# A change to a kernel

A Trainium2 kernel in Tile. Each change is traced through the code before it is run; then its result is given, and at the end why.

## The inputs

From the reference program:

~~~python
D_MODEL = 2048
BATCH = 1
SEQ = 256
DEPTH = 2
N_A_LAYERS = DEPTH // 2
N_B_LAYERS = DEPTH - N_A_LAYERS
RMS_EPS = 1e-6
ROPE_BASE = 10000.0
RET_HEADS = 8
RET_QK_DIM = D_MODEL // RET_HEADS
RET_V_DIM = 2 * D_MODEL // RET_HEADS
RET_CHUNK = 128
MLA_HEADS = D_MODEL // 128
MLA_NOPE_DIM = 128
MLA_ROPE_DIM = 64
MLA_V_DIM = 128
MLA_KV_RANK = 512
MLA_Q_RANK = 3 * MLA_KV_RANK
ATTN_BLOCK = 128
D_FF = 4 * D_MODEL
kernel_name = "yoco_retention_mla_hybrid"
_drawn_inputs = setup_inputs
def setup_inputs(seed: int = 0) -> dict:
    key = jax.random.key(seed)
    ks = jax.random.split(key, 24)
    f32 = jnp.float32
    out_gain = (2.0 * DEPTH) ** -0.5
    def w(k, shape, fan_in, gain=1.0):
        return jax.random.normal(k, shape, f32) * (gain * fan_in ** -0.5)
    def g(k, shape):
        return 1.0 + 0.02 * jax.random.normal(k, shape, f32)
    nA, nB = N_A_LAYERS, N_B_LAYERS
    ret_in_width = 2 * RET_HEADS * RET_QK_DIM + 2 * RET_HEADS * RET_V_DIM
    x = jax.random.normal(ks[0], (BATCH, SEQ, D_MODEL), f32)
    offset = jax.random.randint(ks[1], (BATCH, 1), 0, 1024, dtype=jnp.int32)
    positions = offset + jnp.arange(SEQ, dtype=jnp.int32)[None, :]
    return {
        "x": x,
        "positions": positions,
        "norm_mix": g(ks[2], (DEPTH, D_MODEL)),
        "norm_mlp": g(ks[3], (DEPTH, D_MODEL)),
        "ret_w_in": w(ks[4], (nA, D_MODEL, ret_in_width), D_MODEL),
        "ret_w_out": w(ks[5], (nA, RET_HEADS * RET_V_DIM, D_MODEL), RET_HEADS * RET_V_DIM, out_gain),
        "kv_norm_in": g(ks[6], (D_MODEL,)),
        "mla_w_kv_down": w(ks[7], (D_MODEL, MLA_KV_RANK + MLA_ROPE_DIM), D_MODEL),
        "mla_kv_norm": g(ks[8], (MLA_KV_RANK,)),
        "mla_w_kv_up": w(ks[9], (MLA_KV_RANK, MLA_HEADS * (MLA_NOPE_DIM + MLA_V_DIM)), MLA_KV_RANK),
        "mla_k_nope_norm": g(ks[10], (MLA_NOPE_DIM,)),
        "mla_k_pe_norm": g(ks[11], (MLA_ROPE_DIM,)),
        "mla_w_dq": w(ks[12], (nB, D_MODEL, MLA_Q_RANK), D_MODEL),
        "mla_q_norm": g(ks[13], (nB, MLA_Q_RANK)),
        "mla_w_uq": w(ks[14], (nB, MLA_Q_RANK, MLA_HEADS * (MLA_NOPE_DIM + MLA_ROPE_DIM)), MLA_Q_RANK),
        "mla_q_nope_norm": g(ks[15], (nB, MLA_NOPE_DIM)),
        "mla_q_pe_norm": g(ks[16], (nB, MLA_ROPE_DIM)),
        "mla_w_o": w(ks[17], (nB, MLA_HEADS * MLA_V_DIM, D_MODEL), MLA_HEADS * MLA_V_DIM, out_gain),
        "mlp_w1": w(ks[18], (DEPTH, D_MODEL, D_FF), D_MODEL),
        "mlp_w2": w(ks[19], (DEPTH, D_FF, D_MODEL), D_FF, out_gain),
    }
def setup_inputs(seed=0):
    import zlib
    import numpy as np
    out = dict(_drawn_inputs(seed))
    spreads = {}
    factors = {'norm_mix': 4.4,
     'norm_mlp': 3.551,
     'kv_norm_in': 8.0,
     'mla_kv_norm': 8.0,
     'mla_k_nope_norm': 8.0,
     'mla_k_pe_norm': 8.0,
     'mla_q_norm': 8.0,
     'mla_q_nope_norm': 8.0,
     'mla_q_pe_norm': 8.0}
    for name, (base, spread) in spreads.items():
        noise = np.random.default_rng([zlib.crc32(name.encode()), seed]).standard_normal(out[name].shape)
        drawn = base * np.exp(spread * noise) if base else spread * noise
        out[name] = jnp.asarray(drawn.astype(out[name].dtype))
    for name, factor in factors.items():
        out[name] = (out[name] * factor).astype(out[name].dtype)
    return out
~~~

## The kernel

This version passes the check below. Parts that the changes do not touch are left out, as marked.

~~~python
import itertools
import math
from contextlib import ExitStack
import numpy as np
import concourse.bass as bass
import concourse.tile as tile
from concourse import mybir
from concourse._compat import with_exitstack
F32 = mybir.dt.float32
F32R = mybir.dt.float32r
BF16 = mybir.dt.bfloat16
I32 = mybir.dt.int32
AF = mybir.ActivationFunctionType
ALU = mybir.AluOpType
AX = mybir.AxisListType
PSUM = bass.MemoryType.PSUM
P = 128
NT = 2
S = NT * P
D = 2048
KD = D // P
NB = 4
EPS = 1e-6
RH, RDK, RDV = 8, 256, 512
NOPE, ROPE, MV, KVR, QR = 128, 64, 128, 512, 1536
KV_NBS, Q_NB = (320, 256), 384
GROUPS = (4, 4, 4, 4)
SEVEN = (3, 5, 7)
PI = math.pi
G_MIX0, G_MLP0, G_KV, G_MIX1, G_MLP1 = 0, 16, 32, 48, 64
G_CKV, G_CQ, G_KN, G_QN, G_ALL = 80, 84, 96, 97, 98
C_INVR, C_INVM, C_MASK, C_ID, C_ALL = 0, 128, 160, 544, 672
MAGIC = 1.5 * 2.0**23
MAGIC_HI = 1.5 * 2.0**35
# ... lines 35 to 39 left out
@with_exitstack
def yoco(ctx: ExitStack, tc: tile.TileContext, a):
    nc = tc.nc
    pool = ctx.enter_context(tc.tile_pool(name="sb", bufs=1))
    psum = ctx.enter_context(tc.tile_pool(name="ps", bufs=1, space=PSUM))
    def f2k(shape, name, dtype=F32):
        return pool.tile([P, *shape], dtype, tag="f2k", bufs=14, name=name)
    def small(w, name):
        return pool.tile([P, w], F32, tag="small", bufs=36, name=name)
    def shaped(t, shape):
        v = t[:, : math.prod(shape)]
        return v.rearrange("p (a b) -> p a b", a=shape[0]) if len(shape) == 2 else v
    def bank(tag, shape, name):
        t = psum.tile([P, 512], F32, tag=tag, bufs=4 if tag == "acc" else 2, name=name)
        return shaped(t, shape)
    def two_banks(name):
        return psum.tile([P, 2, 512], F32, tag="at", bufs=1, name=name)
    def act_tile(name, dtype=F32R):
        return pool.tile([P, 2, 2, S], dtype, tag="act", bufs=24, name=name)
    queue = []
    clock, count = [0], itertools.count()
    def later(n, fn):
        queue.append((clock[0] + n, next(count), fn))
    def run_first():
        i = min(range(len(queue)), key=lambda i: queue[i][:2])
        due, _, fn = queue.pop(i)
        fn()
    def tick():
        clock[0] += 1
        while queue and min(q[0] for q in queue) <= clock[0]:
            run_first()
    def need(items, n):
        while len(items) < n:
            run_first()
    gains = pool.tile([P, G_ALL], F32, name="gains")
    cst = pool.tile([P, C_ALL], F32, name="cst")
    pos_i = pool.tile([P, NT], I32, name="pos_i")
    gpe = pool.tile([P, 2 * ROPE], F32, name="gpe")
    nc.scalar.dma_start(gains, a["gains"])
    ident = cst[:, C_ID : C_ID + P]
    mask = cst[:, C_MASK : C_MASK + 3 * P]
    neg_half = pool.tile([P, 16], F32, name="neg_half")
    nc.gpsimd.memset(neg_half, -0.5)
    warm = small(1, "warm")
    nc.scalar.copy(warm, neg_half[:, 0:1])
    nc.gpsimd.dma_start(pos_i, a["pos"])
    nc.gpsimd.dma_start(cst[:, :C_MASK], a["cst"][:, :C_MASK])
    dram = ctx.enter_context(tc.tile_pool(name="dr", bufs=1, space=bass.MemoryType.DRAM))
    x_home = [[dram.tile([P, 512], F32, name=f"xh_{t}_{b}") for b in range(NB)] for t in range(NT)]
    x = [[None] * NB for t in range(NT)]
    def x_tiles(home, name):
        for b in range(NB):
            both = act_tile(f"x_{name}{b}", F32)
            for t in range(NT):
                x[t][b] = both[:, t].rearrange("p i s -> p (i s)")
                nc.gpsimd.dma_start(x[t][b], home(t, b))
    def gain(col):
        return gains[:, col : col + 1]
    def rstd(total, n, w, name):
        m = small(w, f"{name}_m")
        nc.gpsimd.tensor_scalar(m, total, 1.0 / n, EPS, op0=ALU.mult, op1=ALU.add)
        r = small(w, f"{name}_r")
        nc.gpsimd.tensor_tensor(r, m, neg_half[:, :w], op=ALU.pow)
        return r
    def rstds(total, sizes, name):
        w = total.free_size()
        m, r = small(w, f"{name}_m"), small(w, f"{name}_r")
        view = m.rearrange("p (t i h) -> p t i h", t=NT, i=len(sizes))
        for i, n in enumerate(sizes):
            nc.vector.tensor_scalar(view[:, :, i], total[:, :, i], 1.0 / n, EPS, op0=ALU.mult, op1=ALU.add)
        nc.gpsimd.tensor_tensor(r, m, neg_half[:, :w], op=ALU.pow)
        return r.rearrange("p (t i h) -> p t i h", t=NT, i=len(sizes))
    def square_sum(src, acc, name):
        junk = pool.tile([P, 512], BF16, tag="junk", bufs=2, name=f"{name}_sq")
        nc.scalar.activation(junk[:, : src.free_size()], src, AF.Square, accum_out=acc)
    def split(h, l, src, scale=None):
        if scale is None:
            nc.scalar.copy(h, src)
            nc.vector.tensor_tensor(l, src, h.bitcast(F32), op=ALU.subtract)
        else:
            nc.scalar.activation(h, src, AF.Copy, scale=scale)
            nc.vector.scalar_tensor_tensor(
                l, src, scale, h.bitcast(F32), op0=ALU.mult, op1=ALU.subtract
            )
    def split_act(v, src, scales=(None, None)):
        if scales == (None, None):
            split(v[:, :, 0], v[:, :, 1], src)
        else:
            for j in range(2):
                split(v[:, j, 0], v[:, j, 1], src[:, j], scales[j])
    def transposed(srcs, name):
        tp = bank("tp", [2, S], name)
        for j in range(2):
            for t in range(NT):
                nc.tensor.transpose(tp[:, j, t * P : (t + 1) * P], srcs(t, j), ident)
        return tp
    def stream(w, chunk, cols, name, use, done=None, before=None):
        raw = pool.tile([P, 2048], F32, tag="raw", bufs=3, name=f"{name}_raw")
# ... lines 138 to 140 left out
        for half in range(2):
            wh = pool.tile([P, 1024], F32R, tag="wh", bufs=5, name=f"{name}_wh{half}")
            wl = pool.tile([P, 1024], F32R, tag="wl", bufs=5, name=f"{name}_wl{half}")
# ... lines 144 to 159 left out
        tick()
    def piece(w, chunk, acc, act, g, nk, nb, name, before=None, done=None):
        if before is None:
            need(act, 2 * g + 2)
        def use(half, wh, wl):
            for j in range(2):
                k = g * 4 + half * 2 + j
# ... lines 167 to 175 left out
        )
    def gemm_t(w, chunk0, act, nk, name, done):
        acc = accs(512, name)
        n = nk // 8
        for g in range(n):
            need(act, 4 * g + 4)
            def use(half, wh, wl):
                for j in range(4):
                    k = g * 8 + half * 4 + j
                    a = act[k // 2][:, k % 2]
                    for f in range(2):
                        cols = slice(j * 256 + f * P, j * 256 + (f + 1) * P)
                        def low():
                            nc.tensor.matmul(acc[f][:, 0:S], wl[:, cols], a[:, 0], start=False, stop=False)
                        if k > 0:
                            low()
                        nc.tensor.matmul(
                            acc[f], wh[:, cols], a.rearrange("p i s -> p (i s)"), start=k == 0, stop=k == nk - 1
                        )
                        if k == 0:
                            low()
            stream(w, chunk0 + g, 2048, f"{name}{g}", use, (lambda: done(acc)) if g == n - 1 else None)
    def quad(w, chunk, x, mm, name):
        raw = pool.tile([P, 2048], F32, tag="raw", bufs=3, name=f"{name}_raw")
        nc.sync.dma_start(raw, w[chunk])
        v, more = x
        def a(t, k):
            return [v[:, k, i, t * P : (t + 1) * P] for i in range(2)]
        def s(n):
            return [more[:, n // 2, i, n % 2 * P : (n % 2 + 1) * P] for i in range(2)]
        def parts(src, n, part):
            wh = pool.tile([P, 1024], F32R, tag="wh", bufs=5, name=f"{name}_wh{part}")
            wl = pool.tile([P, 1024], F32R, tag="wl", bufs=5, name=f"{name}_wl{part}")
            split(wh[:, : n * 512], wl[:, : n * 512], src)
            return [[i[:, j * 512 : (j + 1) * 512] for i in (wh, wl)] for j in range(n)]
        if more is None:
            b11, b22 = parts(raw[:, 0:1024], 2, 0)
            mm("c11", a(0, 0), b11)
            mm("c21", a(1, 0), b11)
            mm("c12", a(0, 1), b22)
            mm("c22", a(1, 1), b22)
            b12, b21 = parts(raw[:, 1024:], 2, 1)
            mm("c12", a(0, 0), b12)
            mm("c22", a(1, 0), b12)
            mm("c11", a(0, 1), b21)
            mm("c21", a(1, 1), b21)
            return
        b11, b22 = parts(raw[:, 0:1024], 2, 0)
        u = [pool.tile([P, 2, 512], F32, tag="us", bufs=2, name=f"{name}_u{i}") for i in range(2)]
        nc.vector.tensor_tensor(
            u[0], raw[:, 0:1024].rearrange("p (i n) -> p i n", i=2),
            raw[:, 1024:1536].unsqueeze(1).to_broadcast([P, 2, 512]), op=ALU.add,
        )
        nc.vector.tensor_tensor(u[1][:, 0], u[0][:, 0], raw[:, 512:1024], op=ALU.add)
        nc.vector.tensor_tensor(u[1][:, 1], u[1][:, 0], raw[:, 1536:], op=ALU.add)
        mm("p1", a(0, 0), b11)
        mm("c12", s(3), b22)
        (b21,) = parts(raw[:, 1536:], 1, 1)
        mm("c11", a(0, 1), b21)
        u2, u4 = parts(u[1].rearrange("p i n -> p (i n)"), 2, 2)
        mm("c21", a(1, 1), u4)
        mm("p6", s(2), u2)
        u1, u3 = parts(u[0].rearrange("p i n -> p (i n)"), 2, 3)
        mm("p5", s(1), u1)
        mm("p7", s(0), u3)
    def gemm_pair(w, chunk0, act, kinds, name, done):
        made = {}
        total, count = {}, {}
        for seven in kinds:
            for key in ("c11", "c12", "c21"):
                total[key] = total.get(key, 0) + (1 if seven else 2)
            for key in ("p1", "p5", "p6", "p7") if seven else ("c22", "c22"):
                total[key] = total.get(key, 0) + 1
        def get(key):
            if key not in made:
                if key in ("p6", "p7"):
                    both = two_banks(f"{name}_p67")
                    made["p6"], made["p7"] = both[:, 0], both[:, 1]
                else:
                    made[key] = bank("tp" if key[0] == "p" else "acc", [512], f"{name}_{key}")
            return made[key]
        def mm(key, lhs, rhs):
            dst, n = get(key), count.get(key, 0)
            count[key] = n + 1
            (ah, al), (bh, bl) = lhs, rhs
            nc.tensor.matmul(dst, ah, bh, start=n == 0, stop=False)
            nc.tensor.matmul(dst, ah, bl, start=False, stop=False)
            nc.tensor.matmul(dst, al, bh, start=False, stop=n == total[key] - 1)
        for i in range(len(kinds)):
            need(act, i + 1)
            quad(w, chunk0 + i, act[i], mm, f"{name}{i}")
            if i == len(kinds) - 1:
                queue.append((clock[0] + 1, -1, lambda: pair_out(made, name, done)))
            tick()
    def pair_out(c, name, done):
        o = {}
        for key in ("c22", "c12", "c11", "c21", "p1", "p5"):
            o[key] = f2k([512], f"{name}_{key}")
            nc.scalar.copy(o[key], c[key])
        v, u = (f2k([512], f"{name}_{i}") for i in "vu")
        nc.vector.tensor_tensor(v, c["p6"], o["p1"], op=ALU.add)
        nc.vector.tensor_tensor(u, c["p7"], v, op=ALU.add)
        def rest():
            nc.vector.tensor_tensor(v, o["p5"], v, op=ALU.subtract)
            nc.vector.tensor_tensor(o["p5"], o["p5"], u, op=ALU.subtract)
            done([[(o["c11"], o["p1"]), (o["c12"], v)], [(o["c21"], u), (o["c22"], o["p5"])]])
        later(1, rest)
    def summed(c):
        for row in c:
            for block in row:
                nc.vector.tensor_tensor(block[0], block[0], block[1], op=ALU.add)
        return [[block[0] for block in row] for row in c]
    def with_sums(blocks, name):
        blocks = blocks.rearrange("p j (t n) -> p (j t) n", t=NT)
        sums = f2k([4, P], f"{name}_sum")
        nc.vector.tensor_tensor(sums[:, 0:2], blocks[:, 0:2], blocks[:, 1:4:2], op=ALU.subtract)
        nc.vector.tensor_tensor(sums[:, 2], sums[:, 1], blocks[:, 0], op=ALU.subtract)
        nc.vector.tensor_tensor(sums[:, 3], blocks[:, 2], sums[:, 2], op=ALU.add)
        more = act_tile(f"{name}_more")
        split_act(more, sums.rearrange("p (j t) n -> p j (t n)", j=2))
        return more
    def accs(nb, name):
        return [bank("acc", [nb], f"{name}_acc{t}") for t in range(NT)]
    def gemm(w, chunk0, act, nk, nb, name, done, before=None):
        acc = accs(nb, name)
        n = nk // 4
        for g in range(n - 1):
            piece(w, chunk0 + g, acc, act, g, nk, nb, name, before)
        last_piece(w, chunk0, acc, act, nk, nb, name, done, before)
    def last_piece(w, chunk0, acc, act, nk, nb, name, done, before=None):
        g = nk // 4 - 1
        piece(w, chunk0 + g, acc, act, g, nk, nb, name, before, done)
    def gemm_blocks(w, chunk_of, act, nk, name, done):
        n = nk // 4
        first = [accs(512, f"{name}{b}") for b in range(2)]
        for b in range(2):
            for g in range(n - 1):
                piece(w, chunk_of(b) + g, first[b], act, g, nk, 512, f"{name}{b}")
        for b in range(2):
            last_piece(w, chunk_of(b), first[b], act, nk, 512, f"{name}{b}", lambda acc, b=b: done(b, acc))
        for b in range(2, NB):
            gemm(w, chunk_of(b), act, nk, 512, f"{name}{b}", lambda acc, b=b: done(b, acc))
    def x_block_t(blocks, b, g0s, outs, name, sums):
        for k2 in range(2):
# ... lines 320 to 322 left out
            for g0, out in zip(g0s, outs):
# ... lines 324 to 334 left out
                else:
                    split_act(v, tp, scales)
                    out.append((v, None))
    def x_rstd(ss, name):
        r = []
        for t in range(NT):
# ... lines 341 to 343 left out
        return r
    def add_to_x(acc, b, ss, name):
        for t in range(NT):
            for part in acc[t] if isinstance(acc[t], tuple) else (acc[t],):
                nc.vector.tensor_tensor(x[t][b], part, x[t][b], op=ALU.add)
            if ss is not None:
                square_sum(x[t][b], ss[t][:, b : b + 1], f"{name}_{t}{b}")
    def into_next(ss, g0s, outs, r, name, sums=False):
        def done(b, acc):
            add_to_x(acc, b, ss, name)
            blocks = [x[t][b] for t in range(NT)]
            for t in range(NT):
                nc.gpsimd.dma_start(x_home[t][b], blocks[t])
            later(1, lambda: x_block_t(blocks, b, g0s, outs, name, sums))
            if b == NB - 1:
                r.extend(x_rstd(ss, name))
        return done
    c1, c2, c3 = _pi_parts()
    pos_f = pool.tile([P, NT], F32, name="pos_f")
    def sincos(inv, w, name):
        n = NT * w
        ang = f2k([NT, w], f"{name}_ang")
        for t in range(NT):
            nc.gpsimd.tensor_scalar(ang[:, t], inv, pos_f[:, t : t + 1], None, op0=ALU.mult)
        flat = ang.rearrange("p t w -> p (t w)")
        k = f2k([2, n], f"{name}_k")
        for i in range(2):
            nc.gpsimd.tensor_scalar(k[:, i], flat, 1 / (2 * PI), 0.25 * i, op0=ALU.mult, op1=ALU.add)
        nc.gpsimd.tensor_scalar(k, k, MAGIC, -MAGIC, op0=ALU.add, op1=ALU.add)
        kh = f2k([2, n], f"{name}_kh")
        nc.gpsimd.tensor_scalar(kh, k, MAGIC_HI, -MAGIC_HI, op0=ALU.add, op1=ALU.add)
        kl = f2k([2, n], f"{name}_kl")
        nc.gpsimd.tensor_tensor(kl, k, kh, op=ALU.subtract)
        r = f2k([2, n], f"{name}_rr")
        both = flat.unsqueeze(1).to_broadcast([P, 2, n])
        part = f2k([2, n], f"{name}_part")
        def less(dst, src, kk, c):
            nc.gpsimd.tensor_scalar(part, kk, c, None, op0=ALU.mult)
            nc.gpsimd.tensor_tensor(dst, src, part, op=ALU.subtract)
        less(r, both, kh, c1)
        for kk, c in ((kl, c1), (kh, c2), (kl, c2), (k, c3)):
            less(r, r, kk, c)
        nc.gpsimd.tensor_scalar(r[:, 1], r[:, 1], PI / 2, None, op0=ALU.add)
        nc.gpsimd.tensor_scalar(k, r, 1 / (2 * PI), MAGIC, op0=ALU.mult, op1=ALU.add)
        nc.gpsimd.tensor_scalar(k, k, -MAGIC, None, op0=ALU.add)
        for c in (c1, c2 + c3):
            less(r, r, k, c)
        lim = 3.1415925
        nc.gpsimd.tensor_scalar(r, r, lim, -lim, op0=ALU.min, op1=ALU.max)
        def finish():
            sc = f2k([2, NT, w], f"{name}_sc")
            nc.scalar.activation(sc.rearrange("p i t w -> p i (t w)"), r, AF.Sin)
            return sc
        return finish
    scale = (NOPE + ROPE) ** -0.5
    rope_tab = pool.tile([P, 2, S], F32, tag="us", bufs=2, name="rope_tab")
    pe_tabs = [[pool.tile([P, 2, ROPE], F32, name=f"petab{t}{i}") for i in range(2)] for t in range(NT)]
    gqn = pool.tile([P, 1], F32, name="gqn")
    def mla_tables():
        sm = mla_sc[0]()
        for t in range(NT):
            for i, s in ((0, 1.0), (1, scale)):
                tab = pe_tabs[t][i]
                g = gpe[:, i * ROPE : (i + 1) * ROPE]
                for half in range(2):
                    cols = slice(half * 32, half * 32 + 32)
                    other = slice(32 - half * 32, 64 - half * 32)
                    nc.vector.scalar_tensor_tensor(
                        tab[:, 0, cols], sm[:, 1, t], s, g[:, cols], op0=ALU.mult, op1=ALU.mult
                    )
                    nc.vector.scalar_tensor_tensor(
                        tab[:, 1, cols], sm[:, 0, t], s * (2 * half - 1), g[:, other], op0=ALU.mult, op1=ALU.mult
                    )
    def ret_tables():
        nc.vector.tensor_copy(pos_f, pos_i)
        ret_sc.append(sincos(cst[:, C_INVR : C_INVR + 128], 128, "tr"))
    def scale_tables():
        r0.extend(x_rstd(ss0, "n0"))
        sc = ret_sc[0]()
        scaled = f2k([2, NT, P], "tr_scaled")
        for t in range(NT):
            nc.vector.tensor_scalar(scaled[:, :, t], sc[:, :, t], r0[t], None, op0=ALU.mult)
        def turn():
            nc.scalar.copy(rope_tab, transposed(lambda t, j: scaled[:, j, t], "tr_tp"))
        later(1, turn)
    act0, r0, y_act, ret_sc, mla_sc = [], [], [], [], []
    def first_inputs(c):
        t = f2k([2, S], f"x0t_{c}")
        nc.sync.dma_start(t, a["xt"][:, 2 * c : 2 * c + 2, :])
        v = act_tile(f"a0_{c}")
        split_act(v, t, [gain(G_MIX0 + 2 * c + j) for j in range(2)])
        act0.append(v)
    ss0 = [small(NB, f"ss0_{t}") for t in range(NT)]
    def x_in(t, b):
        return a["x"][t * P : (t + 1) * P, b * 512 : (b + 1) * 512]
    def load_x(b):
        for t in range(NT):
            x0 = f2k([512], f"x0_{t}{b}")
            nc.sync.dma_start(x0, x_in(t, b))
            square_sum(x0, ss0[t][:, b : b + 1], f"n0_{t}{b}")
    def start(half):
        first_inputs(half)
        if half == 0:
            ret_tables()
        if half == 7:
            nc.sync.dma_start(cst[:, C_MASK:], a["cst"][:, C_MASK:])
            nc.sync.dma_start(gpe, a["gpe"])
            for b in range(NB):
                later(2 + b, lambda b=b: load_x(b))
            later(5, scale_tables)
            later(12, lambda: mla_sc.append(sincos(cst[:, C_INVM : C_INVM + 32], 32, "tm")))
            later(20, mla_tables)
    def ret_rope(acc, out, name, wait):
        u = f2k([2, S], f"{name}_u")
        for i in range(2):
            nc.scalar.copy(u[:, i], acc[i][:, S:])
            nc.vector.tensor_tensor(u[:, i], acc[i][:, 0:S], u[:, i], op=ALU.add)
        def rotate():
            q = f2k([2, S], f"{name}_q")
            v = f2k([2, S], f"{name}_v")
            cos = rope_tab[:, 1].unsqueeze(1).to_broadcast([P, 2, S])
            nc.vector.tensor_tensor(q, u, cos, op=ALU.mult)
            for i in range(2):
                nc.vector.tensor_tensor(v[:, i], u[:, 1 - i], rope_tab[:, 0], op=ALU.mult)
            nc.vector.tensor_tensor(q[:, 0], q[:, 0], v[:, 0], op=ALU.subtract)
            nc.vector.tensor_tensor(q[:, 1], q[:, 1], v[:, 1], op=ALU.add)
            out.append(q)
        later(wait, rotate)
    def ret_scores(h, qk, out):
        dec = f2k([S], f"dec{h}")
        nc.sync.dma_start(dec, a["decay"][h])
        def go():
            q, k = qk
            sc = bank("tp", [3 * P], f"sc{h}")
            for m in range(NT):
                dst = sc[:, m * S : m * S + S - m * P]
                for j in range(2):
                    nc.tensor.matmul(dst, k[:, j, m * P : (m + 1) * P], q[:, j, m * P : S], start=j == 0, stop=j == 1)
            st = f2k([3 * P], f"st{h}")
            nc.vector.tensor_tensor(st[:, 0:S], sc[:, 0:S], dec, op=ALU.mult)
            nc.vector.tensor_tensor(st[:, S:], sc[:, S:], dec[:, 0:P], op=ALU.mult)
            sh = f2k([3 * P], f"sh{h}", F32R)
            sl = f2k([3 * P], f"sl{h}", F32R)
            split(sh, sl, st)
            out.extend((sh, sl))
        return go
    def ret_out(h, s, v, gate):
        o = two_banks(f"o{h}")
        ys = []
        for t in range(NT):
            for m in range(t + 1):
                lo = m * S + (t - m) * P
                sh, sl = (i[:, lo : lo + P] for i in s)
                vh, vl = v[m]
                nc.tensor.matmul(o[:, t], sh, vh, start=m == 0, stop=False)
                nc.tensor.matmul(o[:, t], sh, vl, start=False, stop=False)
                nc.tensor.matmul(o[:, t], sl, vh, start=False, stop=m == t)
        for t in range(NT):
            so = small(1, f"so{h}{t}")
            square_sum(o[:, t], so, f"o{h}{t}")
            ro = rstd(so, RDV, 1, f"o{h}{t}")
            y = f2k([512], f"y{h}{t}")
            nc.vector.scalar_tensor_tensor(y, o[:, t], ro, gate[t], op0=ALU.mult, op1=ALU.mult)
            ys.append(y)
        def turn():
            for k2 in range(2):
                tp = transposed(lambda t, j: ys[t][:, (2 * k2 + j) * P : (2 * k2 + j + 1) * P], f"ytp{h}{k2}")
                yt = act_tile(f"y{h}{k2}")
                split_act(yt, tp)
                y_act.append(yt)
        later(2, turn)
    for h in range(RH):
        qk, gate, v, s = [], [], [], []
        wait = 7 if h == 0 else 0
        def gated(acc, h=h, gate=gate, wait=wait):
            src = acc
            if wait:
                src = [f2k([512], f"gate_raw{t}") for t in range(NT)]
                for t in range(NT):
                    nc.scalar.copy(src[t], acc[t])
            def silu():
                for t in range(NT):
                    g = f2k([512], f"gate{h}{t}")
                    nc.scalar.activation(g, src[t], AF.Silu, scale=r0[t])
                    gate.append(g)
            later(wait, silu)
        def valued(acc, h=h, v=v, s=s, gate=gate):
            for t in range(NT):
                vh = f2k([512], f"vh{h}{t}", F32R)
                vl = f2k([512], f"vl{h}{t}", F32R)
                split(vh, vl, acc[t], r0[t])
                v.append((vh, vl))
            later(1, lambda: ret_out(h, s, v, gate))
        def keyed(acc, h=h, qk=qk, s=s, wait=wait):
            ret_rope(acc, qk, f"rk{h}", max(wait - 4, 0))
            later(max(wait - 4, 0) + 1, ret_scores(h, qk, s))
        gemm(a["ret_w_gv"], h * 4, act0, KD, 512, f"rg{h}", gated, None if h else start)
        gemm_t(
            a["ret_w_qk"], h * 2, act0, KD, f"rq{h}",
            lambda acc, h=h, qk=qk, wait=wait: ret_rope(acc, qk, f"rq{h}", max(wait - 2, 0)),
        )
        gemm_t(a["ret_w_qk"], (RH + h) * 2, act0, KD, f"rk{h}", keyed)
        gemm(a["ret_w_gv"], (RH + h) * 4, act0, KD, 512, f"rv{h}", valued)
    ss = [small(NB, f"ss1_{t}") for t in range(NT)]
    act, r = [], []
    x_tiles(x_in, "ro")
    gemm_blocks(
        a["ret_w_out"], lambda b: b * 8, y_act, 32, "ro", into_next(ss, [G_MLP0], [act], r, "n1", True)
    )
    def mlp(layer, act, r, done):
        w1, w2 = a[f"mlp_w1_{layer}"], a[f"mlp_w2_{layer}"]
        f0 = 0
        for gi, nf in enumerate(GROUPS):
            hid, blocks = [], []
            kinds = [i in SEVEN for i in range(2 * nf)]
            last = gi == len(GROUPS) - 1
            def up(c, p, hid=hid, blocks=blocks):
                need(r, NT)
                c = summed(c)
                for t in range(NT):
                    for i in range(2):
                        nc.scalar.activation(c[t][i], c[t][i], AF.Relu, scale=r[t])
                def turn(i):
                    for q in (2 * i, 2 * i + 1):
                        name = f"hid{layer}_{p}{q}"
                        tp = transposed(
                            lambda t, j: c[t][q // 2][:, (q % 2 * 2 + j) * P : (q % 2 * 2 + j + 1) * P], f"{name}_tp"
                        )
                        u = f2k([2, S], f"{name}_u")
                        nc.scalar.activation(u, tp, AF.Square)
                        v = act_tile(name)
                        split_act(v, u)
                        blocks.append((v, with_sums(u, name) if len(blocks) in SEVEN else None))
                        hid.append(v)
                later(0, lambda: turn(0))
                later(1, lambda: turn(1))
            for p in range(f0 // 2, (f0 + nf) // 2):
                gemm_pair(
                    w1, p * 8, act, [i in SEVEN for i in range(8)], f"u{layer}_{p}", lambda c, p=p, up=up: up(c, p)
                )
            if last:
                x_tiles(lambda t, b: x_home[t][b], f"mlp{layer}")
            for p in range(2):
                if last and p:
                    for b in (2, 3):
                        need(hid, 2 * nf)
                        gemm(
                            a[f"mlp_w2t_{layer}"], (b - 2) * nf, hid, 4 * nf, 512, f"d{layer}_{gi}{b}",
                            lambda acc, b=b: done(b, acc),
                        )
                    continue
                def add(c, p=p, last=last):
                    for j in range(2):
                        b = 2 * p + j
                        if last:
                            later(2 * j, lambda b=b, j=j: done(b, [c[t][j] for t in range(NT)]))
                            continue
                        for t in range(NT):
                            for part in c[t][j]:
                                nc.gpsimd.dma_start(x_home[t][b], part, accum_op=ALU.add)
                gemm_pair(w2, p * 32 + 2 * f0, blocks, kinds, f"d{layer}_{gi}{p}", add)
            f0 += nf
    ss = [small(NB, f"ss2_{t}") for t in range(NT)]
    act_kv, act_q, r2 = [], [], []
    mlp(0, act, r, into_next(ss, [G_KV, G_MIX1], [act_kv, act_q], r2, "n2"))
    need(r2, 2)
    def pe_rope(dst, u, src, t, i, heads):
        def tab(j, lo, n):
            return pe_tabs[t][i][:, j, lo : lo + n].unsqueeze(1).to_broadcast([P, heads, n])
        nc.vector.tensor_tensor(dst, src, tab(0, 0, 64), op=ALU.mult)
        nc.vector.tensor_tensor(u[:, :, 0:32], src[:, :, 32:64], tab(1, 0, 32), op=ALU.mult)
        nc.vector.tensor_tensor(u[:, :, 32:64], src[:, :, 0:32], tab(1, 32, 32), op=ALU.mult)
        nc.vector.tensor_tensor(dst, dst, u, op=ALU.add)
# ... lines 617 to 619 left out
    kpe_t = pool.tile([P, 2, S], F32R, name="kpe_t")
    def downed(acc, b):
# ... lines 622 to 629 left out
        for t in range(NT):
# ... lines 631 to 645 left out
            kps.append(parts.bitcast(F32))
        def turn():
            tp = transposed(lambda t, j: kps[t][:, j].rearrange("p h c -> p (h c)"), "kpe_tp")
            nc.scalar.copy(kpe_t, tp)
            for k2 in range(2):
                tp = transposed(lambda t, j: down[t][k2][:, j * P : (j + 1) * P], f"ckvtp{k2}")
                v = act_tile(f"ckv{k2}")
                split_act(v, tp, [gain(G_CKV + 2 * k2 + j) for j in range(2)])
                ckv.append(v)
# ... lines 655 to 658 left out
    cq, rq = [], []
    def queried(acc, b):
        cqb = []
        for t in range(NT):
# ... lines 663 to 666 left out
            if b == 2:
                tot = small(1, f"cqtot{t}")
                nc.vector.reduce_sum(tot, ssq[t], axis=AX.X)
                rq.append(rstd(tot, QR, 1, f"cq{t}"))
        def turn():
            for k2 in range(2):
                tp = transposed(lambda t, j: cqb[t][:, (2 * k2 + j) * P : (2 * k2 + j + 1) * P], f"cqtp{b}{k2}")
                v = act_tile(f"cq{b}{k2}")
                split_act(v, tp, [gain(G_CQ + b * 4 + 2 * k2 + j) for j in range(2)])
                cq.append(v)
# ... lines 677 to 679 left out
    k_t, v_s, vs = [], [], []
    def keyed(acc, b):
        if b % 2 == 0:
            vs.append(act_tile(f"v{b}", F32))
        vt = vs[-1][:, b % 2].rearrange("p t (h c) -> p t h c", h=2)
        v_s.append(vt)
        kr = []
        s2 = small(2 * NT, f"skn{b}").rearrange("p (t i h) -> p t i h", t=NT, i=1)
        for t in range(NT):
            src = acc[t].rearrange("p (h c) -> p h c", h=2)
            k = f2k([2, 2, NOPE], f"kn{b}{t}")
            nc.scalar.activation(k[:, 0], src[:, :, 0:NOPE], AF.Copy, scale=rc[t])
            nc.scalar.activation(vt[:, t], src[:, :, NOPE:], AF.Copy, scale=rc[t])
            nc.vector.tensor_tensor(k[:, 1], k[:, 0], k[:, 0], op=ALU.mult)
            nc.vector.reduce_sum(s2[:, t, 0], k[:, 1], axis=AX.X)
            kr.append(k)
        rn = rstds(s2, [NOPE], f"kn{b}")
        for t in range(NT):
            k = kr[t]
            nc.vector.tensor_tensor(
                k[:, 1], k[:, 0], rn[:, t, 0].unsqueeze(2).to_broadcast([P, 2, NOPE]), op=ALU.mult
            )
        def turn():
            tp = transposed(lambda t, j: kr[t][:, 1, j], f"kntp{b}")
            kt = act_tile(f"kt{b}")
            split(kt[:, 0], kt[:, 1], tp, gain(G_KN))
            k_t.append(kt)
        later(2, turn)
    for b in range(8):
        gemm(a["mla_w_kv_up"], b, ckv, 4, 512, f"ku{b}", lambda acc, b=b: keyed(acc, b))
    nc.vector.tensor_scalar(gqn, gain(G_QN), scale, None, op0=ALU.mult)
    o_act = []
    def query(acc, b):
# ... lines 713 to 723 left out
        for t in range(NT):
# ... lines 725 to 738 left out
            qr.append((q, parts.bitcast(F32)))
        def turn():
            tp = transposed(lambda t, j: qr[t][0][:, j, 0:NOPE], f"qntp{b}")
            raw = f2k([2, S], f"qt{b}")
            nc.scalar.activation(raw, tp, AF.Copy, scale=gqn)
            qt = [f2k([2, S], f"qt{b}{i}", F32R) for i in range(2)]
            split(qt[0], qt[1], raw)
            tp = transposed(lambda t, j: qr[t][1][:, j].rearrange("p i c -> p (i c)"), f"qptp{b}")
            qpe = f2k([2, S], f"qpe{b}", F32R)
            nc.scalar.copy(qpe, tp)
            later(3, lambda: score(b, qt, qpe))
        later(3, turn)
    def score(b, qt, qpe):
        sc = two_banks(f"s{b}")
# ... lines 753 to 780 left out
        for t in range(NT):
            for hh in range(2):
                i = 2 * t + hh
                view = p[t][:, hh]
                nc.vector.tensor_scalar(view, view, inv[:, i : i + 1], None, op0=ALU.mult)
        def turn():
            pt = []
            for hh in range(2):
                tp = bank("tp", [3 * P], f"ptp{b}{hh}")
                for i, src in enumerate((p[0][:, hh], p[1][:, hh, 0:P], p[1][:, hh, P:])):
                    nc.tensor.transpose(tp[:, i * P : (i + 1) * P], src, ident)
                o = f2k([3 * P], f"pt{b}{hh}")
                nc.scalar.copy(o, tp)
                pt.append(o)
            later(2, lambda: values(b, pt))
        later(3, turn)
    def values(b, pt):
        o = bank("tp", [2, S], f"ao{b}")
        for hh in range(2):
            nc.tensor.matmul(o[:, hh], v_s[b][:, 0, hh], pt[hh][:, 0:S], start=True, stop=False)
            nc.tensor.matmul(o[:, hh, P:S], v_s[b][:, 1, hh], pt[hh][:, S:], start=False, stop=True)
        v = act_tile(f"ot{b}")
        split_act(v, o)
        o_act.append(v)
    for b in range(8):
        gemm(a["mla_w_uq"], b * 3, cq, 12, Q_NB, f"uq{b}", lambda acc, b=b: query(acc, b))
    ss = [small(NB, f"ss3_{t}") for t in range(NT)]
    act, r = [], []
    x_tiles(lambda t, b: x_home[t][b], "wo")
    gemm_blocks(a["mla_w_o"], lambda b: b * 4, o_act, KD, "wo", into_next(ss, [G_MLP1], [act], r, "n3", True))
    def finish(b, acc):
        add_to_x(acc, b, None, "")
        for t in range(NT):
            nc.sync.dma_start(a["out"][t * P : (t + 1) * P, b * 512 : (b + 1) * 512], x[t][b])
    mlp(1, act, r, finish)
    while queue:
        run_first()
def _chunks(w, nb, kb=4):
    k, n = w.shape
    w = w.reshape(k // (kb * P), kb, P, n // nb, nb).transpose(3, 0, 2, 1, 4)
    return np.ascontiguousarray(w).reshape(-1, P, kb * nb)
def _quads(w):
    k, n = w.shape
    w = w.reshape(k // 256, 2, P, n // 1024, 2, 512).transpose(3, 0, 2, 1, 4, 5)
    w = np.stack([w[:, :, :, 0, 0], w[:, :, :, 1, 1], w[:, :, :, 0, 1], w[:, :, :, 1, 0]], axis=3)
    return np.ascontiguousarray(w).reshape(-1, P, 2048)
# ... lines 827 to 833 left out
    cst = np.zeros((P, C_ALL), f)
# ... lines 835 to 843 left out
def kernel(**inputs):
# ... lines 845 to 848 left out
    def cols(v):
        return v.reshape(-1, P).T
    mix, mlp = g["norm_mix"], g["norm_mlp"]
    gains = np.concatenate(
        [cols(v) for v in (
            mix[0], mlp[0], g["kv_norm_in"], mix[1], mlp[1], g["mla_kv_norm"], g["mla_q_norm"][0],
            g["mla_k_nope_norm"], g["mla_q_nope_norm"][0],
        )], axis=1)
    gpe = np.concatenate([g["mla_k_pe_norm"], g["mla_q_pe_norm"][0]])
    cst, dec = _constants()
    w_in = g["ret_w_in"][0]
    arrays = {
        "x": x,
        "xt": x.T.reshape(KD, P, S).transpose(1, 0, 2),
        "pos": g["positions"].reshape(NT, P).T,
        "gains": gains,
        "gpe": np.broadcast_to(gpe, (P, 2 * ROPE)),
        "cst": cst,
        "decay": dec,
        "ret_w_qk": _chunks(w_in[:, : 2 * RH * RDK], RDK, 8),
        "ret_w_gv": _chunks(np.concatenate([w_in[:, -RH * RDV :], w_in[:, 2 * RH * RDK : -RH * RDV]], axis=1), RDV),
        "ret_w_out": _chunks(g["ret_w_out"][0], 512),
        "mla_w_kv_up": _chunks(g["mla_w_kv_up"], 512),
        "mla_w_dq": _chunks(g["mla_w_dq"][0], 512),
        "mla_w_uq": _chunks(g["mla_w_uq"][0], Q_NB),
        "mla_w_o": _chunks(g["mla_w_o"][0], 512),
    }
    down = g["mla_w_kv_down"]
    arrays["mla_w_kv_down_0"] = _chunks(np.concatenate([down[:, :256], down[:, 512:]], axis=1), KV_NBS[0])
    arrays["mla_w_kv_down_1"] = _chunks(down[:, 256:512], KV_NBS[1])
    for i in range(2):
        arrays[f"mlp_w1_{i}"] = _quads(g["mlp_w1"][i])
        arrays[f"mlp_w2_{i}"] = _quads(g["mlp_w2"][i])
        arrays[f"mlp_w2t_{i}"] = _chunks(g["mlp_w2"][i][-512 * GROUPS[-1] :, 1024:], 512)
    arrays = {n: np.ascontiguousarray(v) for n, v in arrays.items()}
    nc = bacc.Bacc("TRN2", target_bir_lowering=False, num_devices=1)
    aps = {
        n: nc.dram_tensor(f"in_{n}", v.shape, mybir.dt.from_np(v.dtype), kind="ExternalInput").ap()
        for n, v in arrays.items()
    }
    aps["out"] = nc.dram_tensor("out_0", (S, D), F32, kind="ExternalOutput").ap()
# ... lines 890 to 894 left out
~~~

## The check

Each version is built for the chip and then run in the instruction-level simulator with its race detector on. The run must end, and the outputs must be finite and agree with the reference within bounds. A version can fail by a data race, a semaphore race, a deadlock, NaN or inf, wrong values, a read of memory that it has not written, or a refusal by the build. The simulator fills memory that was never written with NaN and refuses most reads of bytes that still belong to an earlier tile. Tile gives a tile its slot at its first write; tiles of one tag take their slots in the order in which the code first writes them, while other ready work may be reordered; a deadlock over slots is found when the kernel is built.

## Change 1, to the kernel above

~~~diff
--- before.py
+++ after.py
@@ -43,7 +43,7 @@
     pool = ctx.enter_context(tc.tile_pool(name="sb", bufs=1))
     psum = ctx.enter_context(tc.tile_pool(name="ps", bufs=1, space=PSUM))
     def f2k(shape, name, dtype=F32):
-        return pool.tile([P, *shape], dtype, tag="f2k", bufs=14, name=name)
+        return pool.tile([P, *shape], dtype, tag="f2k", bufs=15, name=name)
     def small(w, name):
         return pool.tile([P, w], F32, tag="small", bufs=36, name=name)
     def shaped(t, shape):
@@ -82,17 +82,25 @@
     nc.gpsimd.memset(neg_half, -0.5)
     warm = small(1, "warm")
     nc.scalar.copy(warm, neg_half[:, 0:1])
-    nc.gpsimd.dma_start(pos_i, a["pos"])
-    nc.gpsimd.dma_start(cst[:, :C_MASK], a["cst"][:, :C_MASK])
     dram = ctx.enter_context(tc.tile_pool(name="dr", bufs=1, space=bass.MemoryType.DRAM))
     x_home = [[dram.tile([P, 512], F32, name=f"xh_{t}_{b}") for b in range(NB)] for t in range(NT)]
     x = [[None] * NB for t in range(NT)]
-    def x_tiles(home, name):
-        for b in range(NB):
+    def x_tiles(name):
+        def bring(b):
             both = act_tile(f"x_{name}{b}", F32)
             for t in range(NT):
                 x[t][b] = both[:, t].rearrange("p i s -> p (i s)")
-                nc.gpsimd.dma_start(x[t][b], home(t, b))
+                nc.gpsimd.dma_start(x[t][b], x_home[t][b])
+        for b in range(NB):
+            later(2 * b, lambda b=b: bring(b))
+    def to_home(c, p):
+        for j in range(2):
+            for t in range(NT):
+                for part in c[t][j]:
+                    nc.gpsimd.dma_start(x_home[t][2 * p + j], part, accum_op=ALU.add)
+    def into_x(done, c, p):
+        for j in range(2):
+            later(2 * j, lambda j=j: done(2 * p + j, [c[t][j] for t in range(NT)]))
     def gain(col):
         return gains[:, col : col + 1]
     def rstd(total, n, w, name):
@@ -110,7 +118,7 @@
         nc.gpsimd.tensor_tensor(r, m, neg_half[:, :w], op=ALU.pow)
         return r.rearrange("p (t i h) -> p t i h", t=NT, i=len(sizes))
     def square_sum(src, acc, name):
-        junk = pool.tile([P, 512], BF16, tag="junk", bufs=2, name=f"{name}_sq")
+        junk = pool.tile([P, 512], BF16, tag="junk", bufs=1, name=f"{name}_sq")
         nc.scalar.activation(junk[:, : src.free_size()], src, AF.Square, accum_out=acc)
     def split(h, l, src, scale=None):
         if scale is None:
@@ -263,7 +271,8 @@
             nc.tensor.matmul(dst, al, bh, start=False, stop=n == total[key] - 1)
         for i in range(len(kinds)):
             need(act, i + 1)
-            quad(w, chunk0 + i, act[i], mm, f"{name}{i}")
+            v, more = act[i]
+            quad(w, chunk0 + i, (v, more if kinds[i] else None), mm, f"{name}{i}")
             if i == len(kinds) - 1:
                 queue.append((clock[0] + 1, -1, lambda: pair_out(made, name, done)))
             tick()
@@ -425,14 +434,21 @@
             nc.vector.tensor_scalar(scaled[:, :, t], sc[:, :, t], r0[t], None, op0=ALU.mult)
         def turn():
             nc.scalar.copy(rope_tab, transposed(lambda t, j: scaled[:, j, t], "tr_tp"))
-        later(1, turn)
-    act0, r0, y_act, ret_sc, mla_sc = [], [], [], [], []
+        later(2, turn)
+    act0, sums0, r0, ret_sc, mla_sc = [], [], [], [], []
     def first_inputs(c):
         t = f2k([2, S], f"x0t_{c}")
         nc.sync.dma_start(t, a["xt"][:, 2 * c : 2 * c + 2, :])
         v = act_tile(f"a0_{c}")
         split_act(v, t, [gain(G_MIX0 + 2 * c + j) for j in range(2)])
         act0.append(v)
+        sums0.append(None)
+        if c in SEVEN:
+            def sum_up():
+                for j in range(2):
+                    nc.scalar.activation(t[:, j], t[:, j], AF.Copy, scale=gain(G_MIX0 + 2 * c + j))
+                sums0[c] = with_sums(t, f"a0s_{c}")
+            later(9 + c, sum_up)
     ss0 = [small(NB, f"ss0_{t}") for t in range(NT)]
     def x_in(t, b):
         return a["x"][t * P : (t + 1) * P, b * 512 : (b + 1) * 512]
@@ -443,16 +459,21 @@
             square_sum(x0, ss0[t][:, b : b + 1], f"n0_{t}{b}")
     def start(half):
         first_inputs(half)
-        if half == 0:
+        if half == 3:
+            nc.sync.dma_start(pos_i, a["pos"])
+            nc.sync.dma_start(cst, a["cst"])
+            nc.sync.dma_start(gpe, a["gpe"])
+        if half == 5:
             ret_tables()
         if half == 7:
-            nc.sync.dma_start(cst[:, C_MASK:], a["cst"][:, C_MASK:])
-            nc.sync.dma_start(gpe, a["gpe"])
             for b in range(NB):
                 later(2 + b, lambda b=b: load_x(b))
             later(5, scale_tables)
             later(12, lambda: mla_sc.append(sincos(cst[:, C_INVM : C_INVM + 32], 32, "tm")))
             later(20, mla_tables)
+            for b in range(NB):
+                for t in range(NT):
+                    later(20 + b, lambda t=t, b=b: nc.gpsimd.dma_start(x_home[t][b], x_in(t, b)))
     def ret_rope(acc, out, name, wait):
         u = f2k([2, S], f"{name}_u")
         for i in range(2):
@@ -487,7 +508,7 @@
             split(sh, sl, st)
             out.extend((sh, sl))
         return go
-    def ret_out(h, s, v, gate):
+    def ret_out(h, s, v, gate, y_act):
         o = two_banks(f"o{h}")
         ys = []
         for t in range(NT):
@@ -509,47 +530,76 @@
             for k2 in range(2):
                 tp = transposed(lambda t, j: ys[t][:, (2 * k2 + j) * P : (2 * k2 + j + 1) * P], f"ytp{h}{k2}")
                 yt = act_tile(f"y{h}{k2}")
-                split_act(yt, tp)
-                y_act.append(yt)
+                more = None
+                if len(y_act) in SEVEN:
+                    u = f2k([2, S], f"yu{h}{k2}")
+                    nc.scalar.copy(u, tp)
+                    split_act(yt, u)
+                    more = with_sums(u, f"y{h}{k2}")
+                else:
+                    split_act(yt, tp)
+                y_act.append((yt, more))
         later(2, turn)
+    ss = [small(NB, f"ss1_{t}") for t in range(NT)]
+    act, r = [], []
+    halves = [[], []]
+    def ret_projected(h, qk, gate, v, s):
+        wait = 0 if h else 7
+        def keyed(acc):
+            ret_rope(acc, qk, f"rk{h}", max(wait - 4, 0))
+            later(max(wait - 4, 0) + 1, ret_scores(h, qk, s))
+        gemm_t(a["ret_w_qk"], h * 2, act0, KD, f"rq{h}", lambda acc: ret_rope(acc, qk, f"rq{h}", max(wait - 2, 0)))
+        gemm_t(a["ret_w_qk"], (RH + h) * 2, act0, KD, f"rk{h}", keyed)
+    def ret_valued(src, h, s, v, gate):
+        for t in range(NT):
+            vh = f2k([512], f"vh{h}{t}", F32R)
+            vl = f2k([512], f"vl{h}{t}", F32R)
+            split(vh, vl, src[t], r0[t])
+            v.append((vh, vl))
+        later(1, lambda: ret_out(h, s, v, gate, halves[h // 4]))
+    def ret_out_half(i):
+        w = a["ret_w_out"]
+        if i:
+            x_tiles("ro")
+        for p in range(2):
+            first = SEVEN[1:] if i and not p else SEVEN
+            def done(c, p=p):
+                into_x(into_next(ss, [G_MLP0], [act], r, "n1", True), c, p) if i else to_home(c, p)
+            gemm_pair(w, p * 16 + 8 * i, halves[i], [k in first for k in range(8)], f"ro{i}{p}", done)
     for h in range(RH):
         qk, gate, v, s = [], [], [], []
-        wait = 7 if h == 0 else 0
-        def gated(acc, h=h, gate=gate, wait=wait):
-            src = acc
-            if wait:
+        if h == 0:
+            def gated(acc, gate=gate):
                 src = [f2k([512], f"gate_raw{t}") for t in range(NT)]
                 for t in range(NT):
                     nc.scalar.copy(src[t], acc[t])
-            def silu():
-                for t in range(NT):
-                    g = f2k([512], f"gate{h}{t}")
-                    nc.scalar.activation(g, src[t], AF.Silu, scale=r0[t])
-                    gate.append(g)
-            later(wait, silu)
-        def valued(acc, h=h, v=v, s=s, gate=gate):
+                def silu():
+                    for t in range(NT):
+                        g = f2k([512], f"gate0{t}")
+                        nc.scalar.activation(g, src[t], AF.Silu, scale=r0[t])
+                        gate.append(g)
+                later(7, silu)
+            gemm(a["ret_w_gv0"], 0, act0, KD, 512, "rg0", gated, start)
+            ret_projected(h, qk, gate, v, s)
+            gemm(
+                a["ret_w_gv0"], 4, act0, KD, 512, "rv0",
+                lambda acc, v=v, s=s, gate=gate: ret_valued(acc, 0, s, v, gate),
+            )
+            continue
+        def paired(c, h=h, gate=gate, v=v, s=s):
+            c = summed(c)
             for t in range(NT):
-                vh = f2k([512], f"vh{h}{t}", F32R)
-                vl = f2k([512], f"vl{h}{t}", F32R)
-                split(vh, vl, acc[t], r0[t])
-                v.append((vh, vl))
-            later(1, lambda: ret_out(h, s, v, gate))
-        def keyed(acc, h=h, qk=qk, s=s, wait=wait):
-            ret_rope(acc, qk, f"rk{h}", max(wait - 4, 0))
-            later(max(wait - 4, 0) + 1, ret_scores(h, qk, s))
-        gemm(a["ret_w_gv"], h * 4, act0, KD, 512, f"rg{h}", gated, None if h else start)
-        gemm_t(
-            a["ret_w_qk"], h * 2, act0, KD, f"rq{h}",
-            lambda acc, h=h, qk=qk, wait=wait: ret_rope(acc, qk, f"rq{h}", max(wait - 2, 0)),
-        )
-        gemm_t(a["ret_w_qk"], (RH + h) * 2, act0, KD, f"rk{h}", keyed)
-        gemm(a["ret_w_gv"], (RH + h) * 4, act0, KD, 512, f"rv{h}", valued)
-    ss = [small(NB, f"ss1_{t}") for t in range(NT)]
-    act, r = [], []
-    x_tiles(x_in, "ro")
-    gemm_blocks(
-        a["ret_w_out"], lambda b: b * 8, y_act, 32, "ro", into_next(ss, [G_MLP0], [act], r, "n1", True)
-    )
+                nc.scalar.activation(c[t][0], c[t][0], AF.Silu, scale=r0[t])
+                gate.append(c[t][0])
+            ret_valued([c[t][1] for t in range(NT)], h, s, v, gate)
+        ret_projected(h, qk, gate, v, s)
+        if h == RH // 2:
+            ret_out_half(0)
+        need(r0, NT)
+        while None in [sums0[k] for k in SEVEN]:
+            run_first()
+        gemm_pair(a["ret_w_gv"], (h - 1) * 8, list(zip(act0, sums0)), [k in SEVEN for k in range(8)], f"rp{h}", paired)
+    ret_out_half(1)
     def mlp(layer, act, r, done):
         w1, w2 = a[f"mlp_w1_{layer}"], a[f"mlp_w2_{layer}"]
         f0 = 0
@@ -582,7 +632,7 @@
                     w1, p * 8, act, [i in SEVEN for i in range(8)], f"u{layer}_{p}", lambda c, p=p, up=up: up(c, p)
                 )
             if last:
-                x_tiles(lambda t, b: x_home[t][b], f"mlp{layer}")
+                x_tiles(f"mlp{layer}")
             for p in range(2):
                 if last and p:
                     for b in (2, 3):
@@ -593,14 +643,7 @@
                         )
                     continue
                 def add(c, p=p, last=last):
-                    for j in range(2):
-                        b = 2 * p + j
-                        if last:
-                            later(2 * j, lambda b=b, j=j: done(b, [c[t][j] for t in range(NT)]))
-                            continue
-                        for t in range(NT):
-                            for part in c[t][j]:
-                                nc.gpsimd.dma_start(x_home[t][b], part, accum_op=ALU.add)
+                    into_x(done, c, p) if last else to_home(c, p)
                 gemm_pair(w2, p * 32 + 2 * f0, blocks, kinds, f"d{layer}_{gi}{p}", add)
             f0 += nf
     ss = [small(NB, f"ss2_{t}") for t in range(NT)]
@@ -806,7 +849,7 @@
         gemm(a["mla_w_uq"], b * 3, cq, 12, Q_NB, f"uq{b}", lambda acc, b=b: query(acc, b))
     ss = [small(NB, f"ss3_{t}") for t in range(NT)]
     act, r = [], []
-    x_tiles(lambda t, b: x_home[t][b], "wo")
+    x_tiles("wo")
     gemm_blocks(a["mla_w_o"], lambda b: b * 4, o_act, KD, "wo", into_next(ss, [G_MLP1], [act], r, "n3", True))
     def finish(b, acc):
         add_to_x(acc, b, None, "")
@@ -857,6 +900,9 @@
     gpe = np.concatenate([g["mla_k_pe_norm"], g["mla_q_pe_norm"][0]])
     cst, dec = _constants()
     w_in = g["ret_w_in"][0]
+    gv = np.stack(
+        [w_in[:, -RH * RDV :].reshape(D, RH, RDV), w_in[:, 2 * RH * RDK : -RH * RDV].reshape(D, RH, RDV)], axis=2
+    )
     arrays = {
         "x": x,
         "xt": x.T.reshape(KD, P, S).transpose(1, 0, 2),
@@ -866,8 +912,9 @@
         "cst": cst,
         "decay": dec,
         "ret_w_qk": _chunks(w_in[:, : 2 * RH * RDK], RDK, 8),
-        "ret_w_gv": _chunks(np.concatenate([w_in[:, -RH * RDV :], w_in[:, 2 * RH * RDK : -RH * RDV]], axis=1), RDV),
-        "ret_w_out": _chunks(g["ret_w_out"][0], 512),
+        "ret_w_gv0": _chunks(gv[:, 0].reshape(D, 2 * RDV), RDV),
+        "ret_w_gv": _quads(gv[:, 1:].reshape(D, (RH - 1) * 2 * RDV)),
+        "ret_w_out": _quads(g["ret_w_out"][0]),
         "mla_w_kv_up": _chunks(g["mla_w_kv_up"], 512),
         "mla_w_dq": _chunks(g["mla_w_dq"][0], 512),
         "mla_w_uq": _chunks(g["mla_w_uq"][0], Q_NB),
~~~

### Trace

1. Hunks in order.
 - `f2k` goes from 14 to 15 slots and `junk` from 2 to 1.
 - The early loads of `pos_i` and `cst` move into `start(3)`, on the sync queue.
 - `x_tiles` becomes four deferred `bring(b)` calls that read `x_home`. `to_home` and `into_x` are new.
 - `gemm_pair` drops `more` when `kinds[i]` is false.
 - The `rope_tab` turn is delayed from 1 to 2. `sums0` holds sums of inputs 3, 5 and 7.
 - `x_home` is first filled by DRAM-to-DRAM copies.
 - `ret_out` builds `more` for y tiles. Heads 1 to 7 compute gate and value by `gemm_pair` (`acc`, `tp`, `at` banks).
 - `ret_w_out` runs in two halves of two pairs each. The host layouts follow.

2. Space. One more `f2k` slot is 512 fp32, 2048 bytes. One fewer `junk` slot is 512 bf16, 1024 bytes. Growth is 1 KiB per partition. Other pool sizes are unchanged.

3. Is `cst` read before its load? `sincos(cst[:, C_INVR...])` is called from `ret_tables` in `start(5)`. The load is in `start(3)`, earlier in code, and the same holds for `pos_i` and `pos_f`. `ident` is first read by the turn in `scale_tables`, later still. Closed by `if half == 3:`.

4. Is `rope_tab` written before `rotate`? The gate gemm has 4 streams, so `start(7)` falls at clock 3, `scale_tables` at 8 and the turn at 10. If `done` runs at the tick after the last stream, as `pair_out` does, rq finishes at 6 and rotates at 6+5=11, and rk finishes at 8 and rotates at 8+3=11. Both follow 10. The place where `stream` calls `done` is left out, so an immediate call (rotate at 10, pushed before the turn) cannot be excluded. This stays a small doubt.

5. `sums0`: the tasks are due at 1+12=13, 2+14=16 and 3+16=19. Head 1 reaches its pair at clock 16 and `while None in [...]` runs the queue until all three exist. The held inputs add three `f2k` tiles. At clock 13 the live set is 3 inputs, 2 gates, sh and sl, and 4 value tiles: 11, and `sums` makes 12, under 15. At clock 15 the mla `sincos` adds 6 to 2 inputs, 2 y and one q: 11. Closed.

6. `x_home`: the copies are due from clock 23 to 26. The first `to_home` accumulate comes after head 3. Tile tracks these DRAM tiles, so copy, accumulates and `bring` reads are ordered. `bring(3)` is due 6 ticks after `x_tiles`, while the first `done` follows 8 quads. Closed.

7. `act` slots: `act0` 8 plus 3 sums, plus one half of y at 8 plus 3, is 22 of 24. In the second half the 11 y tiles, 4 x tiles and the first 5 next-layer tiles make 20. Closed.

8. PSUM in a pair. `acc` has 4 slots for c11, c12, c21, c22. `tp` has 2 slots, both taken by p1 and p5 at the first seven-product quad and held until `pair_out` copies them. `at` is held by p6/p7. So between that quad and `pair_out`, a task that needs `tp` must wait. `pair_out` itself opens with six `f2k` tiles. Question: does any deferred task use `tp`, and then a new `f2k` tile, inside that window? Such a task would have to write its `f2k` tile before `o["p1"]` takes one.

9. Heads 1 to 7. With the last quad at clock C, `pair_out` is at C+1, `rest` at C+2, `ret_out` at C+3 and its turn at C+5. The next head's rq and rk take clocks C+1 to C+4, so the turn runs before the pair starts. `ret_scores` runs at C+6, after quad 0, and the seven starts at quad 3. Closed. For `ret_out_half(0)` the same scores task runs after its quad 0, and head 3's turn has already run.

10. `ret_out_half(1)`, p=0. It follows the pair of head 7 directly. Quad 0 is at C+1, and the tick after quad 3 is C+5, where head 7's turn runs. `first = SEVEN[1:]` delays p1/p5 to quad 5, so both `tp` slots are still available. `ret_out(7)` takes `at` at C+3, before p6. Closed by that line.

11. `ret_out_half(1)`, p=1, where `first` is `SEVEN`. Let T be the clock of p=0's last quad.
 - tick T+1: `pair_out`, which queues `rest` for T+2.
 - quad 0 at T+1; tick T+2: `rest`, then `into_x`, then `done(0)` in the same tick. `x_block_t` for b=0 is due T+3 and `done(1)` is due T+4.
 - quad 1; tick T+3: `x_block_t` for b=0, with `tp` free.
 - quad 2; tick T+4: `done(1)`, and `x_block_t` for b=1 is due T+5.
 - quad 3 at T+4: a seven; `mm("p1", ...)` and `mm("p5", ...)` first write both `tp` slots.
 - tick T+5: `x_block_t` for b=1 runs, after them in code order.
 `need(act, i + 1)` finds `halves[1]` already full, so it brings nothing forward.

12. What does that task need? Most of `x_block_t` is left out. It appends two entries per b, so b=1 makes entries 2 and 3 of `act`. The MLP pair uses `kinds` with 3 in `SEVEN`, and `quad` then reads `more`, so entry 3 needs `with_sums`, which writes `sums = f2k([4, P], ...)` from the transposed block.

13. Can it proceed? Its transposes need a `tp` slot. Those belong to p1 and p5, whose last readers are `nc.scalar.copy(o[key], c[key])` in p=1's `pair_out`. Those `o` tiles are `f2k` tiles written later in code than `sums`, so they take slots after it. `sums` waits for the transpose, the transpose for p1 or p5, their copy for an `o` slot, and that for `sums`. The cycle closes, and free `f2k` slots do not help because first writes keep code order. Only an unseen deferral of the sum past `pair_out` would break it.

14. Is this shape new? The old last MLP group used plain `gemm` for its second half, which takes no `tp` for products, and the old `ret_w_out` used `gemm_blocks`. The `mlp` turns finish at T+3, before quad 3. So p=1 here is the only pair with x blocks turned inside it.

15. Remaining: `_quads(gv[:, 1:])` gives 8 chunks per head, matching `(h - 1) * 8`; `ret_w_out` gives 16 per p with `8 * i` inside. `c[t][0]` is gate and `c[t][1]` value, as stacked. Values agree.

16. Forecast: the wait cycle over `tp` and `f2k` in `ro11` is met when slots are assigned, before any run, and ranks above the doubt in step 4. A deadlock is expected at the build.

Verdict before the run: it deadlocks (chance of passing: 17 in 100).

### Result

The version deadlocked.

~~~text
DeadlockException: Deadlock detected!
Tile rp13_u1_1180 (needed by I-1182, InstTensorTensor from kernel.py::237) is waiting for a slot of tag 'us' of pool 'sb' (bufs=2); all of that tag's slots are held by rope_tab_81, rp13_u0_1179.
Tile rp16_raw_1298 (needed by I-1299, InstDMACopy from kernel.py::208) is waiting for a slot of tag 'raw' of pool 'sb' (bufs=3); all of that tag's slots are held by rp13_raw_1173, rp14_raw_1220, rp15_raw_1254.
If the tiles on a line above must be live at the same time, raise bufs= for their tag or give some of them another tag.
  line 937, in kernel: with tile.TileContext(nc) as tc:
~~~

## Trying a fix

`rp13_u1` needs a `us` slot; `rope_tab` and `rp13_u0` hold both (bufs=2). `rp1` is the new pair of head 1, and quad 3 is its first seven. `rope_tab` must survive to head 7's `rotate`, while `u[1]` is computed from `u[0]`, so neither slot comes free. The new `gemm_pair(a["ret_w_gv"], ...)` call set it off; the raw line follows from it. `rope_tab` needs a slot outside `us`. Printed pools leave little room, so it can share one with `kpe_t`, first written after its last read and equally large.
Steps 11 to 13 name a second cycle, in `ro11`. The same delay `2 * j` puts block 3's `x_block_t` at T+5 of the first MLP pair, after quad 3 took both `tp` slots. Delay `j` puts both blocks before quad 3, which another `first` would not.

~~~diff
--- before.py
+++ after.py
@@ -101,5 +101,5 @@
     def into_x(done, c, p):
         for j in range(2):
-            later(2 * j, lambda j=j: done(2 * p + j, [c[t][j] for t in range(NT)]))
+            later(j, lambda j=j: done(2 * p + j, [c[t][j] for t in range(NT)]))
     def gain(col):
         return gains[:, col : col + 1]
@@ -406,5 +406,5 @@
         return finish
     scale = (NOPE + ROPE) ** -0.5
-    rope_tab = pool.tile([P, 2, S], F32, tag="us", bufs=2, name="rope_tab")
+    rope_tab = pool.tile([P, 2, S], F32, tag="tab", bufs=1, name="rope_tab")
     pe_tabs = [[pool.tile([P, 2, ROPE], F32, name=f"petab{t}{i}") for i in range(2)] for t in range(NT)]
     gqn = pool.tile([P, 1], F32, name="gqn")
@@ -661,5 +661,5 @@
     sck = [small(2, f"sck{t}") for t in range(NT)]
     rc, ckv = [], []
-    kpe_t = pool.tile([P, 2, S], F32R, name="kpe_t")
+    kpe_t = pool.tile([P, 2, S], F32R, tag="tab", bufs=1, name="kpe_t")
     def downed(acc, b):
         for t in range(NT):
~~~

Both `us` slots now serve `u0` and `u1`, and the shared 2 KiB slot leaves the space total where it was. With delay `j`, `done` runs at T+2 and T+3 and the turns at T+3 and T+4, ahead of quad 3; four `f2k` tiles are freed a tick earlier. Left are the doubt of step 4, the unseen lines of `x_block_t` and `stream`, the tight space, and accuracy with more seven-product quads. These weigh moderately. Chance of passing: 77 in 100.

The patched version read memory that it had not written, or went out of bounds.

~~~text
RuntimeError: Attempt to read data for sbuf tensor ss2_0_6494 (id: 1247) accessed memory that's potentially conflicting with
  - o21_m_2151 (line 48, id: 405)
~~~

### A second try, on top of the first

The slot deadlock is gone; the build ends, and another fault that it hid shows. `ss2_0` has four columns, and a read of it touches bytes still belonging to `o21_m`, an earlier `small` tile: some columns were never written.
In `ret_out_half(1)` the inner `done` calls `into_next(ss, ...)` only when it runs. For p=1 that is at `rest`, two ticks after the pair's last quad, hence inside `mlp(0, ...)`, after `ss` was rebound to the `ss2` tiles. Blocks 2 and 3 put their sums in columns 2 and 3 there, and `x_rstd` reads all four; columns 0 and 1 went to `ss1`. The old `gemm_blocks` call evaluated `into_next` at once. A repair can fix `ss` when `ret_out_half` defines `done`. Defaults do it, for `act` and `r` too, which are also rebound later.

~~~diff
--- before.py
+++ after.py
@@ -564,5 +564,5 @@
         for p in range(2):
             first = SEVEN[1:] if i and not p else SEVEN
-            def done(c, p=p):
+            def done(c, p=p, ss=ss, act=act, r=r):
                 into_x(into_next(ss, [G_MLP0], [act], r, "n1", True), c, p) if i else to_home(c, p)
             gemm_pair(w, p * 16 + 8 * i, halves[i], [k in first for k in range(8)], f"ro{i}{p}", done)
~~~

The defaults are evaluated while `ss` still names the `ss1` tiles, so all four blocks fill one pair of sums before `x_rstd` reads it, and `ss2` is left to the MLP's own `into_next`. `gemm_pair` passes one argument, so the defaults hold. No tile is added, and no `bufs=` or clock changes. The other deferred functions printed bind their values or use names not rebound. What remains is accuracy with the added seven-product quads and the left-out lines. Chance of passing: 88 in 100.

The patched version passed the check.

The last try passes: the patches cure both messages, and `ss` bound at definition is confirmed, though nothing was run on a chip. Not proven alone: the delay `j`, which rests on the left-out `x_block_t`, and the defaults for `act` and `r`. Given up: `kpe_t` now waits for `rope_tab`'s last read. Calling `into_next` once in `ret_out_half`, before its loop over `p`, would mend the second fault too.

## Why change 1 failed

A slot is free only after its tile's last access. That rule is Tile's, and the message names the holders. Before the change `gemm_pair` ran only in `mlp`, after the last `rotate`, so `quad` never asked for `us` tiles while `rope_tab` was live. The second fault follows Python's rule that a nested function looks up an outer variable when it runs; the old call passed its lists at once.

On a chip. The build stops while the instructions are being ordered, so no program exists and nothing reaches a chip.

The trace in hindsight. The forecast outcome came, by a wrong cause: steps 11 to 13 decided it with a `tp`/`f2k` cycle in `ro11`, while the message names `us` and `raw`.
Step 9's "Closed." for heads 1 to 7 examined `tp` and `at` but not `us`; no step counts that tag.
Step 14's "the only pair" is false: `u0_0` follows `ro11`, and the x block of b=3 falls due after its quad 3 likewise.
Step 13 rests on the left-out `x_block_t`, and that cycle was never run by itself; the patched version avoids it in both pairs by the delay `j`.
Step 11 follows blocks 0 and 1, whose `done` still finds the `ss1` tiles. No step follows blocks 2 and 3, whose late `done` finds the `ss2` tiles, and step 15's "Values agree." did not look there.
The pass bears on step 4 too: it keeps the delays of `rotate` and of the `rope_tab` turn, and no unwritten read of `rope_tab` was reported.

To carry over. When a change calls a helper earlier, list every pool tag the helper allocates and check which long-lived tiles still hold slots of that tag until their last reader in code. When it defers a call, check which outer variables are rebound before the call runs.
